# A change to a kernel

A Trainium2 kernel in Tile. Each change is traced through the code before it is run; then its result is given, and at the end why.

## The inputs

From the reference program:

~~~python
D_MODEL = 1024
BATCH = 1
SEQ = 256
DEPTH = 1
CTX_LEN = 256
GRID_W = 64
D_MIX = 1024
HEAD_DIM = 64
N_Q_HEADS = 8
N_KV_HEADS = 2
Q_PER_KV = N_Q_HEADS // N_KV_HEADS
D_ATTN = N_Q_HEADS * HEAD_DIM
D_KV = N_KV_HEADS * HEAD_DIM
N_GM_GROUPS = 8
GM_GROUP_DIM = 64
D_GM = N_GM_GROUPS * GM_GROUP_DIM
CHUNK = 128
Q_BLOCK = 128
D_IN = D_ATTN + 2 * D_KV + 2 * D_GM
ROPE_THETA = 10000.0
N_EXPERTS = 16
CAPACITY_FACTOR = 2
EXPERT_FF = 2048
EPS = 1e-6
DEPTH_2 = 2
MIX_W = 512
N_BRANCH = 4
SWA_HEADS = 8
SWA_KV_HEADS = 2
SWA_WINDOW = 128
CONV_K = 3
NSA_HEADS = 8
NSA_KV_HEADS = 2
CMP_BLOCK = 32
CMP_STRIDE = 16
CMP_HIDDEN = 256
SEL_BLOCK = 64
SEL_TOPK = 16
NSA_WINDOW = 512
RET_HEADS = 4
RET_QK_DIM = 64
RET_V_DIM = 128
RET_CHUNK = 128
ROPE_BASE = 10000.0
D_FF = 2816
SWA_Q = SWA_HEADS * HEAD_DIM
SWA_KV = SWA_KV_HEADS * HEAD_DIM
NSA_Q = NSA_HEADS * HEAD_DIM
NSA_KV = NSA_KV_HEADS * HEAD_DIM
RET_QK = RET_HEADS * RET_QK_DIM
RET_V = RET_HEADS * RET_V_DIM
def setup_inputs(seed=0):
    out = dict(first_inputs(seed))
    for name, value in second_inputs(seed + 1).items():
        if name != "x":
            out[name + "_2"] = value
    return out
def setup_inputs(seed=0):
    import zlib
    import numpy as np
    out = dict(_drawn_inputs(seed))
    spreads = {}
    factors = {'q_gain': 8.0,
     'k_gain': 8.0,
     'ffn1_norm_2': 3.608,
     'merge_gate_bias_2': 8.0,
     'swa_q_gain_2': 23.153,
     'swa_k_gain_2': 80.776,
     'swa_sinks_2': 200.0,
     'nsa_q_gain_2': 67.173,
     'nsa_k_gain_2': 65.395,
     'cmp_pos_k_2': 24.534,
     'cmp_pos_v_2': 40.875,
     'ret_norm_gain_2': 23.028,
     'ffn2_norm_2': 5.539}
    for name, (base, spread) in spreads.items():
        noise = np.random.default_rng([zlib.crc32(name.encode()), seed]).standard_normal(out[name].shape)
        drawn = base * np.exp(spread * noise) if base else spread * noise
        out[name] = __import__('jax').numpy.asarray(drawn.astype(out[name].dtype))
    for name, factor in factors.items():
        out[name] = (out[name] * factor).astype(out[name].dtype)
    return out
~~~

## The kernel

This version passes the check below. Parts that the changes do not touch are left out, as marked.

~~~python
from collections import deque
from contextlib import ExitStack, contextmanager
import numpy as np
import concourse.bacc as bacc
import concourse.bass as bass
import concourse.tile as tile
from concourse import mybir
from concourse.bass_utils import run_bass_kernel_spmd
from collections import deque
F32 = mybir.dt.float32
F32R = mybir.dt.float32r
BF16 = mybir.dt.bfloat16
# ... lines 13 to 22 left out
class Sched:
    def __init__(self):
        self.now = 0.0
        self.tasks = []
        self.n = 0
    def spawn(self, gen, prio=0):
        done = Event()
        self.n += 1
        self.tasks.append([prio, self.n, self.now, None, gen, done])
        self.tasks.sort(key=lambda t: t[:2])
        return done
    def fire(self, ev, delay=0.0):
        ev.t = self.now + delay
    def _ready(self, t):
        if t[3] is not None:
            if t[3].t is None:
# ... lines 39 to 41 left out
    def run(self):
        while self.tasks:
            best, soon = None, None
            for t in self.tasks:
                r = self._ready(t)
                if r is None:
                    continue
                if r <= self.now:
                    best = t
                    break
                soon = r if soon is None else min(soon, r)
            if best is None:
                assert soon is not None, "strands wait for each other"
                self.now = soon
# ... lines 56 to 58 left out
            except StopIteration:
                self.tasks.remove(best)
                self.fire(best[5])
                continue
            if isinstance(y, Event):
                best[3], best[2] = y, self.now
            else:
                best[3], best[2] = None, self.now + y
class Core:
    def __init__(self, ctx, tc, A):
        self.tc, self.nc, self.A = tc, tc.nc, A
        self.S = Sched()
# ... lines 71 to 82 left out
    def psum(self, **kw):
        self.n_psum += 1
        with ExitStack() as c:
            for n, b in kw.items():
                setattr(self, n, c.enter_context(self.tc.tile_pool(name=f"{n}{self.n_psum}", bufs=b, space=PSUM,
                                                                             reuse_waits="tile")))
            yield
    n_psum = 0
    def bank(self, pool=None):
        return (pool or self.acc).tile([128, 512], F32, name="bank")
    def mm(self, out, lhsT, rhs, start, stop, **kw):
        n = rhs.free_size()
        m = lhsT.free_size()
        d = rhs.dtype
        if d == F32:
            c = max(4 * n, 2 * m) / 2.4
        elif d == F32R:
            c = max(n, 2 * m) / 2.4
        else:
            c = max(n, m) / 2.4
        self.S.now += c
        return self.nc.tensor.matmul(out, lhsT, rhs, start=start, stop=stop, **kw)
# ... lines 105 to 107 left out
        self.mm(out, wh, xl, False, False)
        self.mm(out, wl, xh, False, stop)
    def tp(self, out, x):
        k = x.shape[0]
        self.S.now += 60
        self.nc.tensor.transpose(out, x, self.ident[0:k, 0:k])
    def split(self, full, hi, lo):
        self.nc.scalar.copy(hi, full)
        self.nc.vector.tensor_tensor(lo, full, hi.bitcast(F32), ALU.subtract)
    def rsqrt(self, E, out, v):
        p, n = out.shape
        t = self.sm.tile([128, 16], F32, name="rs_t")[0:p, 0:n]
        u = self.sm.tile([128, 16], F32, name="rs_u")[0:p, 0:n]
        def square():
            if n == 1 and E is self.nc.vector:
                E.scalar_tensor_tensor(t, out, v, out, ALU.mult, ALU.mult)
            else:
                E.tensor_tensor(t, out, out, ALU.mult)
                E.tensor_tensor(t, t, v, ALU.mult)
        E.tensor_scalar(out.bitcast(I32), v.bitcast(I32), -0.5, float(0x5F1FFFF9), ALU.mult, ALU.add)
        square()
        E.tensor_scalar(t, t, -0.703952253, 0.703952253 * 2.38924456, ALU.mult, ALU.add)
        E.tensor_tensor(out, out, t, ALU.mult)
        square()
        E.tensor_scalar(u, t, 0.375, -1.25, ALU.mult, ALU.add)
        E.tensor_tensor(u, u, t, ALU.mult)
# ... lines 134 to 140 stand in the diff
        self.n_dma = self.n_split = self.n_rel = 0
        self.pos = 0
        self.last_piece = {}
        self.tiles, self.rawt, self.slot = {}, {}, {}
        self.slots = deque()
# ... lines 146 to 151 stand in the diff
    def piece(self, r, idx):
        self.pieces.append((r, idx))
        self.last_piece[r] = len(self.pieces) - 1
    def plain(self, *src):
        r = self.raw(*src)
        self.piece(r, None)
    def add_slots(self, pool, n):
        self.slots.extend([pool] * n)
    def retire(self, pool):
        self.retired.add(pool)
        self.slots = deque(p for p in self.slots if p is not pool)
    def _gone(self, r):
        p = self.last_piece[r]
        return p < (self.n_rel if self.pieces[p][1] is None else self.n_split - len(self.late))
    def load(self):
        C, nc = self.C, self.C.nc
        while self.n_dma < len(self.raws) and (self.n_dma < self.RAW or self._gone(self.n_dma - self.RAW)):
            t = C.raw.tile([128, 2048], F32, name="raw", tag="raw")
            o, vs = 0, []
            for i, src in enumerate(self.raws[self.n_dma]):
                n = int(np.prod(src.shape[1:]))
# ... lines 173 to 185 stand in the diff
        while limit and self.n_split < len(self.pieces):
            r, idx = self.pieces[self.n_split]
            if r >= self.n_dma:
                if not self.late:
                    return
# ... lines 191 to 196 stand in the diff
                if len(self.slots) <= lag:
                    return
                limit -= 1
                pool = self.slots.popleft()
                self.slot[self.n_split] = pool
                s = self.rawt[r][0][idx]
                n = int(np.prod(s.shape[1:]))
                h, l = [pool.tile([128, 1024], F32R, name=x, tag=x)[:, 0:n].rearrange("p (a b) -> p a b", a=s.shape[1])
                        for x in ("wh", "wl")]
                nc.scalar.copy(h, s)
                self.tiles[self.n_split] = (h, l)
                self.finish(0)
                self.late.append((h, l, s))
            self.n_split += 1
            self.load()
    def finish(self, n):
        while len(self.late) > n:
            h, l, s = self.late.popleft()
            self.C.nc.vector.tensor_tensor(l, s, h.bitcast(F32), ALU.subtract)
    def take(self, n):
# ... lines 217 to 223 stand in the diff
    def free(self, n):
        for _ in range(n):
            pool = self.slot.pop(self.n_rel, None)
            if pool is not None and pool not in self.retired:
                self.slots.append(pool)
            self.n_rel += 1
        if not self.hold:
            self.pump()
class Ring:
    def __init__(self, C, pool, n):
        self.C, self.pool, self.n = C, pool, n
        self.src, self.tiles = [], {}
        self.n_dma = self.n_rel = self.pos = 0
    def add(self, *src):
        self.src.append(src)
    def start(self):
        self.shift = -len(self.src) % (4 + self.n)
        self.pump()
    def pump(self):
        C, nc = self.C, self.C.nc
        S = 4 + self.n
        while self.n_dma < len(self.src) and self.n_dma < self.n_rel + S:
            i = self.n_dma
            own = (i + self.shift) % S >= 4
            t = (self.pool if own else C.raw).tile([128, 2048], F32, name="ring" if own else "raw")
            vs, o = [], 0
            for d, s in self.src[i]:
                n = int(np.prod(s.shape[1:]))
                p0 = d[0] if d else 0
                v = t[p0:p0 + s.shape[0], o:o + n]
                if len(s.shape) == 3:
                    v = v.rearrange("p (a b) -> p a b", a=s.shape[1])
                nc.sync.dma_start(v, s)
                if not d or d[1]:
                    o += n
            self.tiles[i] = t
            self.n_dma += 1
    def take(self, n=1):
        p = self.pos
        self.pos += n
        assert self.n_dma >= self.pos
        return [self.tiles.pop(i) for i in range(p, p + n)]
    def free(self, n=1):
        self.n_rel += n
        self.pump()
# ... lines 269 to 294 left out
class Stage1:
    NE = 16
    def __init__(self, C, ctx, x):
        self.C = C
        nc, A = C.nc, C.A
# ... lines 300 to 345 left out
        A, R = self.C.A, self.ring
# ... lines 347 to 376 left out
        C, nc = self.C, self.C.nc
# ... lines 378 to 390 left out
    def matvec(self, g, pairs=False):
        C, nc, R = self.C, self.C.nc, self.ring
        ps = C.bank()
        n = 4 if pairs else 8
        for k in range(n):
            (w,) = R.take()
# ... lines 397 to 399 left out
            R.free()
            C.S.now -= 2500
# ... lines 402 to 406 left out
        C, nc = self.C, self.C.nc
# ... lines 408 to 421 left out
        C = self.C
# ... lines 423 to 433 left out
        C, nc = self.C, self.C.nc
# ... lines 435 to 471 left out
    def attn_job(self, b, i):
        C, nc = self.C, self.C.nc
        V = nc.vector
        sc = [C.bank(C.big) for g in range(2)]
# ... lines 476 to 478 left out
        C.S.now -= 800
        ps = []
        for g in range(2):
# ... lines 482 to 489 left out
            ps.append(p)
        yield 5000
        pT = []
        for g in range(2):
# ... lines 494 to 501 left out
            pT.append(t)
        yield 1500
        o = C.bank(C.big)
# ... lines 505 to 510 left out
    def main(self, x, first_ev, stream):
        C, nc, S, R = self.C, self.C.nc, self.C.S, self.ring
# ... lines 513 to 543 left out
        rows_done = S.spawn(rows(), 8)
        yield from self.matvec(0)
# ... lines 546 to 549 left out
        for v in range(2):
            sc = s1.tile([128, 8], F32, name=f"sc{v}")
            V.tensor_copy(sc.rearrange("p (j c) -> p j c", j=2), MT[:, 2:4, :, v])
            a.append(self.modcols(sc, 0, v))
# ... lines 554 to 562 left out
        (w,) = R.take()
        w = w.rearrange("p (k f) -> p k f", k=8)
        for u in range(2):
            for b in range(2):
                ps = C.bank()
# ... lines 568 to 572 left out
                evs.append(S.spawn(self.head_post(ps[:, 0:128], 2, b, 1, u == 0, self.kT[:, :, 256 * u + 128 * b:256 * u + 128 * b + 128]), 0))
        R.free()
        ws = [q.rearrange("p (k f) -> p k f", k=4) for q in R.take(2)]
        for b in range(2):
            ps = C.bank()
# ... lines 578 to 580 left out
            evs.append(S.spawn(self.head_post(ps, 8, b, 0, True, self.qT[:, :, bs(b)]), 0))
        R.free(2)
# ... lines 583 to 585 left out
        def worker():
            for e in list(evs):
                yield e
            while jobs:
                yield from self.attn_job(*jobs.pop(0))
            S.fire(attn_done, 1000)
        S.spawn(worker(), 1)
        vvn = t.tile([128, 2, 512], F32, name="OH", bufs=1)
        ws = [q.rearrange("p (k f) -> p k f", k=4) for q in R.take(2)]
        for b in range(2):
            ps = C.bank()
# ... lines 597 to 602 left out
        R.free(2)
        (w,) = R.take()
# ... lines 605 to 611 left out
        R.free()
        uT = self.b4([128, 4, 256])
        for i in range(2):
            (w,) = R.take()
            w = w.rearrange("p (k f) -> p k f", k=8)
            ps = C.bank().rearrange("p (a b) -> p a b", a=2)
# ... lines 618 to 622 left out
            R.free()
            nc.scalar.activation(uT[:, 2 * i:2 * i + 2], ps, AF.Gelu)
        Yg = uT
        for b in range(2):
            ps = C.bank().rearrange("p (a b) -> p a b", a=4)
# ... lines 628 to 636 left out
        yield from self.matvec(1)
# ... lines 638 to 647 left out
        p1 = S.spawn(part1(), 0)
        yield p1
        yield from self.matvec(2, True)
# ... lines 651 to 653 left out
        def part2():
# ... lines 655 to 660 left out
            a2.append(self.modcols(sc2, 1, 0))
        p2 = S.spawn(part2(), 0)
        yield attn_done
        ps = [[C.bank(C.big) for n in range(2)] for b in range(2)]
# ... lines 665 to 669 left out
        for k in range(4):
            if k % 2 == 0:
                w = kf(R.take()[0])
# ... lines 673 to 675 left out
            if k % 2:
                R.free()
        ws = [kf(q) for q in R.take(2)]
        yield p2
        a2 = a2[0]
        xh = [u1.tile([128, 2, 1024], F32R, name="h8", bufs=2) for _ in range(2)]
# ... lines 682 to 684 left out
        def second(b):
# ... lines 686 to 692 left out
            for n in range(2):
                xn.append(t.tile([128, 512], F32, name=("pT", "p")[b], bufs=2 + b))
# ... lines 695 to 705 left out
            pr = C.bank()
# ... lines 707 to 716 left out
        for b in range(2):
# ... lines 718 to 720 left out
            ev2.append(S.spawn(second(b), 0))
        R.free(2)
        yield from self.matvec(3, True)
# ... lines 724 to 736 left out
        ps2 = C.bank()
        C.mm(ps2, self.sel[:, 2], self.M, True, True)
        nc.scalar.copy(gt2, ps2)
        y = [[C.bank(C.big) for n in range(2)] for b in range(2)]
# ... lines 741 to 752 left out
        pos = s1.tile([128, 2, 16], F32, name="pos")
        V.tensor_scalar(pos, mask, -1000.0, 1000.0, ALU.mult, ALU.add)
        V.tensor_tensor(pos.rearrange("p b e -> p (b e)"), pos.rearrange("p b e -> p (b e)"), cnt[:, 0:32], ALU.add)
        OHr = t.tile([128, 2, 16, 32], F32R, name="OH", bufs=1)
        for b in range(2):
            V.tensor_tensor(OHr[:, b], self.slot[:, None, :].to_broadcast([128, 16, 32]),
                            pos[:, b][:, :, None].to_broadcast([128, 16, 32]), ALU.is_equal)
        OH = OHr.bitcast(F32)
        xe = []
        for k in range(8):
            if k % 4 == 0:
                xe.append(self.h8([128, 4, 512]))
            ps = C.bank()
# ... lines 766 to 773 left out
        for e in range(self.NE):
            A = []
            for w3 in range(2):
                ps = C.bank()
                for k in range(8):
                    (w,) = R.take()
# ... lines 780 to 782 left out
                    R.free()
                A.append(ps)
# ... lines 785 to 801 left out
            if e == self.NE - 1:
                stream.load()
            for r in range(4):
                ws = [kf(q) for q in R.take(2)]
# ... lines 806 to 809 left out
                        C.mm(Y[32 * q:32 * q + 32], hT[:, ft % 4, 32 * (ft // 4):32 * (ft // 4) + 32],
                             ws[half][:, i, 512 * n:512 * n + 512], r + i == 0, r == 3 and i == 1)
                R.free(2)
            ys = t.tile([128, 512], F32, name="xn")
            V.tensor_tensor(ys, Y, gt2, ALU.mult)
            for b in range(2):
                for n in range(2):
                    ro = slice(64 * n, 64 * n + 64)
                    C.mm(y[b][n], GT[ro, bs(b)], ys[ro], False, e == self.NE - 1)
            yield 0
        for b in range(2):
            v2 = [C.sm.tile([128, 2], F32, name="ss2") for _ in range(2)]
            for n in range(2):
                c = slice(512 * n, 512 * n + 512)
                V.tensor_tensor(x[:, b, c], y[b][n], gfin[:, c], ALU.mult)
                for i, src in enumerate((x[:, b, c], y[b][n])):
                    junk = t.tile([128, 512], F32, name="xn")
                    nc.scalar.activation(junk, src, AF.Square, accum_out=v2[i][:, n:n + 1])
            vs = []
            for i in range(2):
                v = C.sm.tile([128, 1], F32, name=f"fin{i}")
                V.tensor_scalar(v, v2[i][:, 0:1], v2[i][:, 1:2], 1.0 / 1024, ALU.add, ALU.mult)
                vs.append(v)
            m2, m1 = vs
            V.tensor_scalar(m1, m1, EPS, None, ALU.add)
# ... lines 835 to 841 stand in the diff
    f = np.float32
    i = np.arange(128)
    k = {}
    k["k_ident"] = np.eye(128, dtype=f)
    k["k_identb"] = np.eye(128).astype(ml_dtypes.bfloat16)
    causal = np.where(i[None, :] <= i[:, None], 0.0, NEG)
    prev = np.where(i[None, :] > i[:, None], 0.0, NEG)
    n = np.arange(16)
    cmp_ = []
    for b in range(2):
        ok = (n[None, :] < 15) & (16 * n[None, :] + 31 <= b * 128 + i[:, None])
        cmp_.append(np.where(ok, 0.0, NEG))
    k["k_mask"] = np.concatenate([causal, prev] + cmp_, 1).astype(ml_dtypes.bfloat16)
    inv = (f(10000.0) ** (-np.arange(32, dtype=f) / f(32))).astype(f)
    ang = (np.arange(256, dtype=f)[:, None] * inv[None, :]).astype(f)
    cs = np.stack([np.cos(ang), np.sin(ang)], 1).astype(f)
    k["k_rot2"] = np.ascontiguousarray(cs.reshape(2, 128, 64).transpose(1, 0, 2)).reshape(128, 128)
    lg = np.log(1.0 - 2.0 ** (-5.0 - np.arange(4)))
    d0 = (np.arange(256)[None, :] - i[:, None]).astype(np.float64)
    dec = np.stack([np.where(d0 >= 0, np.exp(d0 * lg[h]), 0.0) * 0.125 for h in range(4)], 1)
    k["k_dec"] = dec.astype(f).reshape(128, 1024)
    return k
class Stage2:
    TAIL = 5
    def __init__(self, C, ctx):
        self.C = C
        nc, A = C.nc, C.A
        cst = ctx.enter_context(C.tc.tile_pool(name="cst2", bufs=1))
# ... lines 870 to 879 left out
        C, nc, A = self.C, self.C.nc, self.C.A
# ... lines 881 to 910 left out
        W.add_slots(ctx.enter_context(self.C.tc.tile_pool(name="whl", bufs=6, side="right", reuse_waits="tile")), 6)
    def begin(self, ctx, W):
        C, nc, A = self.C, self.C.nc, self.C.A
        self.W = W
        P = lambda n, b, **kw: ctx.enter_context(C.tc.tile_pool(name=n, bufs=b, reuse_waits="tile", **kw))
        cst = P("cst2b", 1)
        C.htp, C.wk = P("htp", 1), P("wk", 2)
        self.dec = cst.tile([128, 4, 256], F32, name="dec")
        self.cmpB = cst.tile([128, 2, 16, 32], F32, name="cmpB")
    def open_more(self):
        C = self.C
# ... lines 922 to 927 left out
        C = self.C
# ... lines 929 to 934 left out
        self.C = C
        A = C.A
# ... lines 937 to 975 left out
                W.piece(r, (a, slice(3 * j, 3 * j + 3)))
            r = W.raw(win[768:1024, c0:c0 + w].rearrange("(k p) f -> p k f", p=128))
            W.piece(r, (a, slice(0, 2)))
    def plan_t(self, W, win, c0):
        r = W.raw(win[:, c0:c0 + 256].rearrange("(k p) f -> p k f", p=128))
        for j in range(2):
            W.piece(r, (slice(None), slice(None), slice(j * 128, j * 128 + 128)))
    def plan_branch(self, W, l, n):
        A = self.C.A
        win, wb = A["w_in_2"][l], A["w_branch_2"][l, n]
        a = slice(None)
        for d4 in range(2):
            wc = wb[:, d4 * 512:d4 * 512 + 512]
            if n in (0, 2):
                wc = wc.rearrange("(g k d) f -> g d k f", g=2, d=64)
                B = W.raw(wc[0], wc[1])
            else:
                B = W.raw(wc.rearrange("(k p) f -> p k f", p=128))
            for d2 in range(2):
                c0 = 5144 + n * 1024 + d4 * 512 + d2 * 256
                G = W.raw(win[:, c0:c0 + 256].rearrange("(k p) f -> p k f", p=128))
                W.piece(B, (a, a, slice(d2 * 256, d2 * 256 + 256)))
                for j in range(2):
                    W.piece(G, (a, a, slice(j * 128, j * 128 + 128)))
    def plan_mix(self, W, l):
# ... lines 1001 to 1012 stand in the diff
        self.plan_branch(W, l, 2)
        for i in range(2):
            for c0 in (768, 1792, 1280):
                self.plan_t(W, win, c0 + 256 * i)
        self.plan_branch(W, l, 3)
        self.plan_branch(W, l, 1)
        wo = A["w_out_2"][l]
        for i in range(4):
            r = W.raw(wo[256 * i:256 * i + 256].rearrange("(k p) f -> p k f", p=128))
            for j in range(2):
                W.piece(r, (slice(None), slice(j, j + 1)))
    def new_h(self):
        C = self.C
        return (C.htp.tile([128, 8, 256], F32R, name="hh"), C.htp.tile([128, 8, 256], F32R, name="hl"))
    def norm_blk(self, x, b, gain, h, stats=None):
        C, nc = self.C, self.C.nc
        V = nc.vector
        self.W.hold = True
        r = C.sm.tile([128, 1], F32, name="rstd")
        if stats:
            C.rsqrt(V, r, stats[1])
        else:
            v2 = C.sm.tile([128, 2], F32, name="ss2")
            for n in range(2):
                junk = C.wk.tile([128, 512], F32, name="xn", tag="xn", bufs=3)
# ... lines 1038 to 1043 left out
        for n in range(2):
            xn = C.wk.tile([128, 512], F32, name="xn", tag="xn", bufs=3)
            V.tensor_scalar(xn, x[:, b, n * 512:n * 512 + 512], r, None, ALU.mult)
            xs.append(xn)
# ... lines 1048 to 1057 left out
        self.W.hold = False
# ... lines 1059 to 1063 left out
    def ffn(self, x, h, ev, after, retire=False):
        C, nc, W, S = self.C, self.C.nc, self.W, self.C.S
        V = nc.vector
        hid = [None] * 11
        down = [[C.bank(C.big) for n in range(2)] for b in range(2)]
# ... lines 1069 to 1081 left out
        ws = W.take(8)
# ... lines 1083 to 1094 left out
        for b in range(2):
            yield ev[b]
            o = slice(b * 128, b * 128 + 128)
            for c in range(2):
                ps = C.bank()
                for i in range(4):
# ... lines 1101 to 1104 left out
                    if b:
                        W.free(1)
                    yield 0
                done.append(S.spawn(first(ps, b, c), 0))
        for f in range(4, 22):
            ps = C.bank()
            for i in range(2):
                (w,) = W.take(1)
# ... lines 1113 to 1116 left out
                W.free(1)
# ... lines 1118 to 1123 left out
            if f - 4 < 22 - self.TAIL:
                (w,) = W.take(1)
# ... lines 1126 to 1128 left out
                W.free(1)
# ... lines 1130 to 1133 left out
        ws = W.take(22 - f0)
        for blk in range(2):
            for i in range(22 - f0):
                dn(f0 + i, blk, ws[i])
                if blk:
                    W.free(1)
# ... lines 1140 to 1146 left out
        C = self.C
# ... lines 1148 to 1151 left out
    def nchunk(self, h, width, post):
        C, W = self.C, self.W
        pss = [C.bank() for b in range(2)]
        parts = [(0, 256), (256, 256)] if width == 512 else [(0, width)]
        for c0, w in parts:
            ks = self.KS[w]
            ws = W.take(len(ks))
            for b in range(2):
                for p, k in zip(ws, ks):
                    self.nmm(h, p, pss[b][:, c0:c0 + w], b, w, k)
                    if b:
                        W.free(1)
# ... lines 1164 to 1166 left out
    def tchunk(self, h, post):
        C, W = self.C, self.W
        ps = C.bank().rearrange("p (a b) -> p a b", a=2)
        for j in range(2):
            (w,) = W.take(1)
# ... lines 1172 to 1175 left out
            W.free(1)
        post(ps)
    def head_rstd(self, x, n):
        C, nc = self.C, self.C.nc
# ... lines 1180 to 1190 left out
    def q_post(self, ps, b, qT):
        C, nc = self.C, self.C.nc
# ... lines 1193 to 1195 left out
        r = yield from self.head_rstd(x, 8)
# ... lines 1197 to 1204 left out
    def k_post(self, ps, b, kT, gain):
        C, nc = self.C, self.C.nc
        kn = C.wk.tile([128, 2, 64], F32, name="kn")
        nc.scalar.copy(kn.rearrange("p g d -> p (g d)"), ps)
        r = yield from self.head_rstd(kn.rearrange("p g d -> p (g d)"), 2)
# ... lines 1210 to 1215 left out
    def softmax(self, ss, p, nsink=None, factor=None, clamp=False):
        C, nc = self.C, self.C.nc
# ... lines 1218 to 1225 left out
        if nsink is not None:
# ... lines 1227 to 1236 left out
        if nsink is not None:
# ... lines 1238 to 1247 left out
        if factor is not None:
# ... lines 1249 to 1255 left out
        C, nc = self.C, self.C.nc
# ... lines 1257 to 1268 left out
    def pipe(self, items):
        S = self.C.S
        def strand(scores, turn, values):
            p = yield from scores()
# ... lines 1273 to 1275 left out
            yield from values(t)
        done = []
        for j, it in enumerate(items):
            if j > 1:
                yield done[j - 2]
            done.append(S.spawn(strand(*it), 2))
# ... lines 1282 to 1285 left out
        return self.C.wk.tile([128, 512], F32, name="p", bufs=3)
# ... lines 1287 to 1290 left out
    def swa_items(self, l, qT, kT, v, Y):
        C, items = self.C, []
        ns = self.nsink[:, l].rearrange("p (g i) -> p g i", g=2)
        M0, M1 = self.mask[:, 0:128], self.mask[:, 128:256]
        def item(b, ii):
            L = 128 * (b + 1)
            R = len(ii)
            def scores():
                sc = [C.bank(C.att) for g in range(2)]
# ... lines 1300 to 1310 left out
                yield from self.softmax([t[:, 0:R * L].rearrange("p (r k) -> p r k", r=R) for t in sc],
                                        p.rearrange("p (g r k) -> p g r k", g=2, r=R), nsink=ns[:, :, ii[0]:ii[0] + R])
                return p
            def values(pT):
                for j, i in enumerate(ii):
                    o = C.bank(C.att)
# ... lines 1317 to 1320 left out
                    C.S.now -= 213 * (b + 1)
                    yield from self.y_out(o, Y, i, b)
            return scores, lambda p: self.turn(p, 4), values
        for ii in ((0, 1), (2, 3)):
            items.append(item(0, ii))
        for i in range(4):
            items.append(item(1, (i,)))
        return items
    def cmp_items(self, qT, kcT, gt, pcT):
        C, items = self.C, []
        def item(b):
            def scores():
                sc = [C.bank(C.att) for g in range(2)]
# ... lines 1334 to 1339 left out
                yield from self.softmax([t[:, 0:64].rearrange("p (r k) -> p r k", r=4) for t in sc], self.pc[b][:, :, :, 0:16],
                                        factor=gt[:, b].rearrange("p (g i) c -> p g i c", g=2)[:, :, :, 0], clamp=True)
            def turn(_):
                self.transp(self.pc[b].rearrange("p a b c -> p (a b c)"), 2, pcT[b])
            return scores, turn, lambda _: iter(())
        return [item(b) for b in range(2)]
    def nsa_items(self, qT, kT, v, gt, vc, pcT, Y):
        C, items = self.C, []
        M0 = self.mask[:, 0:128]
        outs = {}
        def item(b, i, ww):
# ... lines 1351 to 1353 left out
            def scores():
                sc = [C.bank(C.att) for g in range(2)]
# ... lines 1356 to 1364 left out
                yield from self.softmax(s, p.rearrange("p (g r k) -> p g r k", g=2, r=R), factor=f)
                return p
            def values(pT):
                if w0 == 0:
                    outs[b, i] = C.bank(C.att)
# ... lines 1370 to 1375 left out
                C.S.now -= 213 * R * (b + 1)
                if ww[-1] == 1:
# ... lines 1378 to 1381 left out
                    yield from self.y_out(outs.pop((b, i)), Y, i, b)
                yield 0
            return scores, lambda p: self.turn(p, 4), values
        for i in range(4):
            items.append(item(0, i, (0, 1)))
        for i in range(4):
            for w in range(2):
                items.append(item(1, i, (w,)))
        return items
    def compress(self, l, kk, kcT, vc):
        C, nc, A = self.C, self.C.nc, self.C.A
# ... lines 1393 to 1398 left out
        for kv in range(2):
            for g in range(2):
                src = kk[:, 2 * kv + g].rearrange("p (n s) -> p n s", s=16)
                for half in range(2):
                    V.tensor_tensor(
                        self.cmpB[:, kv, 8 * half:8 * half + 8, 16 * g:16 * g + 15].rearrange("p a n -> p n a"),
                        src[:, half:half + 15, 0:16:2],
                        cols[:, 72 + 16 * kv + 8 * half:80 + 16 * kv + 8 * half][:, None, :].to_broadcast([128, 15, 8]),
                        ALU.add)
        C.S.fire(self.ev_B, 3000)
        yield self.ev_hid
        ps = self.hid_ps
# ... lines 1411 to 1433 left out
        ps = C.bank(C.att)
        for c in range(2):
            C.mm(ps[0:32, 0:64], hT[:, c, 0], w2[:, 0, c], c == 0, c == 1)
        kn = C.wk.tile([32, 2, 64], F32, name="kcn", bufs=1)
        for d in range(2):
            nc.scalar.copy(kn[:, d], ps[0:32, 0:64])
        ps = C.bank(C.att)
        for g in range(2):
            if g:
                rep(1)
                yield 1500
            for c in range(2):
                C.mm(ps[:, 64 * g:64 * g + 64], hv[:, c].rearrange("p a b -> p (a b)"), w2[:, 1, c], c == 0, c == 1)
        nc.scalar.copy(vc.rearrange("p g d -> p (g d)"), ps[:, 0:128])
        sq = C.wk.tile([32, 64], F32, name="kcsq", bufs=1)
        v1 = C.sm.tile([32, 1], F32, name="kcv")
        nc.scalar.activation(sq, kn[:, 0], AF.Square, accum_out=v1)
        yield 1000
        E = nc.gpsimd
        E.tensor_scalar(v1, v1, 1.0 / 64, EPS, ALU.mult, ALU.add)
        r = C.sm.tile([32, 1], F32, name="kcr")
        C.rsqrt(E, r, v1)
        E.tensor_scalar(kn, kn, r, None, ALU.mult)
        yield 3000
        tp = C.tr.tile([128, 512], F32, name="tr")
# ... lines 1459 to 1477 stand in the diff
        rs = []
        cos = self.rot[:, b, 0][:, None, :].to_broadcast([128, 8, 32])
        sin = self.rot[:, b, 1][:, None, :].to_broadcast([128, 8, 32])
        src = ps.rearrange("p (h e d) -> p h e d", e=2, d=32)
        rr = C.wk.tile([128, 8, 2, 32], F32, name="qn")
        t1 = C.wk.tile([128, 512], F32, name="sq")[:, 0:256].rearrange("p (h d) -> p h d", d=32)
        V.tensor_tensor(rr[:, :, 0], src[:, :, 0], cos, ALU.mult)
        V.tensor_tensor(t1, src[:, :, 1], sin, ALU.mult)
        V.tensor_tensor(rr[:, :, 0], rr[:, :, 0], t1, ALU.subtract)
        V.tensor_tensor(rr[:, :, 1], src[:, :, 0], sin, ALU.mult)
        t2 = C.wk.tile([128, 512], F32, name="sq")[:, 0:256].rearrange("p (h d) -> p h d", d=32)
        V.tensor_tensor(t2, src[:, :, 1], cos, ALU.mult)
        V.tensor_tensor(rr[:, :, 1], rr[:, :, 1], t2, ALU.add)
        yield 6000
        tp = C.tr.tile([128, 512], F32, name="tr")
        flat = rr.rearrange("p h e d -> p (h e d)")
        for i in range(4):
            C.tp(tp[:, i * 128:i * 128 + 128], flat[:, i * 128:i * 128 + 128])
        nc.scalar.copy(qkT[:, :, b * 128:b * 128 + 128], tp.rearrange("p (w t) -> p w t", w=4))
        yield 1000
    def ret_job(self, l, qkT, v, sg, Y, evs):
        C, nc = self.C, self.C.nc
        V = nc.vector
        cols = self.cols[l]
        for e in evs:
            yield e
        att = []
        for h in range(4):
            ro = slice(64 * (h % 2), 64 * (h % 2) + 64)
            kT, qT = qkT[ro, 2 + h // 2], qkT[ro, h // 2]
            ps = C.bank(C.att)
# ... lines 1509 to 1513 left out
            att.append(a)
# ... lines 1515 to 1517 left out
        for b in range(2):
            ps = C.bank(C.att).rearrange("p (a b) -> p a b", a=4)
            for h in range(4):
                e = slice(128 * h, 128 * h + 128)
                if b == 0:
                    C.mm(ps[:, h], att[h][:, 0:128], v[:, 0, e], True, True)
                else:
                    C.mm(ps[:, h], att[h][:, 128:256], v[:, 0, e], True, False)
                    C.mm(ps[:, h], att[h][:, 256:384], v[:, 1, e], False, True)
# ... lines 1527 to 1560 left out
    def m4(self, dtype=F32):
        return self.mx.tile([128, 4, 256], dtype, name="m4", bufs=4)
    def mix(self, x, l, h, ev, after):
        C, nc, A, S, W = self.C, self.C.nc, self.C.A, self.C.S, self.W
        V = nc.vector
        cols = self.cols[l]
        mx = self.mx
        self.ev_kk, self.ev_B, self.ev_hid = Event(), Event(), Event()
        self.pc = [mx.tile([128, 2, 4, 32], F32, name=f"pc{b}") for b in range(2)]
        for b in range(2):
            nc.gpsimd.memset(self.pc[b][:, :, :, 16:32], 0.0)
        self.chv = mx.tile([128, 2, 4, 32], F32, name="chv")
        nc.gpsimd.memset(self.chv[:, :, :, 16:32], 0.0)
        self.cw2 = mx.tile([128, 2, 2, 64], F32, name="cw2")
        qTa, qTc, kk = self.m4(), self.m4(), self.m4()
        nc.gpsimd.memset(kk[64:128, :, 255:256], 0.0)
        kT = mx.tile([128, 2, 256], F32, name="nkT")
        v = mx.tile([128, 2, 2, 128], F32, name="nv")
        gt = mx.tile([128, 2, 8, 3], F32, name="gt")
        kcT = mx.tile([128, 32], F32, name="kcT")
        vc = mx.tile([128, 2, 64], F32, name="vc")
        pcT = [mx.tile([128, 2, 128], F32, name=f"pcT{b}") for b in range(2)]
        kTa = mx.tile([128, 256], F32, name="akT")
        va = mx.tile([128, 2, 128], F32, name="av")
        cdone = S.spawn(self.compress(l, kk, kcT, vc), 1)
        evs = []
        post = lambda gen: evs.append(S.spawn(gen, 0))
        def strand(waits, gen):
            def g():
                for e in waits:
                    yield e
                yield from gen()
            return S.spawn(g(), 2)
# ... lines 1594 to 1596 left out
        ws = W.take(6)
        ks = self.KS[256] * 3
        for b in range(2):
            yield ev[b]
            ps = [C.bank() for _ in range(2)]
            for i in range(6):
                c0 = 256 if i // 2 == 1 else 0
                self.nmm(h, ws[i], ps[i // 4][:, c0:c0 + 256], b, 256, ks[i])
                if b:
                    W.free(1)
# ... lines 1607 to 1612 left out
        swa = strand(list(evs), lambda: self.pipe(self.swa_items(l, qTa, kTa, va, Ya)))
        evs = []
        post = lambda gen: evs.append(S.spawn(gen, 0))
        def kc_post(ps, b):
            n = C.wk.tile([128, 4, 2, 64], F32, name="qn")
            nc.scalar.copy(n, ps[:, 0:256].rearrange("p (a d) -> p a d", d=64)[:, :, None, :].to_broadcast([128, 4, 2, 64]))
            yield 3000
            t = C.tr.tile([128, 512], F32, name="tr")
            for i in range(4):
                C.tp(t[:, i * 128:i * 128 + 128], n[:, i].rearrange("p a d -> p (a d)"))
            t4 = t.rearrange("p (a t) -> p a t", a=4)
            V.tensor_copy(kk[0:64, :, b * 128:b * 128 + 128], t4[0:64])
            if b == 0:
                nc.scalar.copy(kk[64:128, :, 0:127], t4[64:128, :, 1:128])
            else:
                nc.scalar.copy(kk[64:128, :, 127:255], t4[64:128])
                S.fire(self.ev_kk, 500)
            yield 1000
        def post_ks(ps, b):
            nc.scalar.copy(v[:, b, 0], ps[:, 128:256])
            post(self.k_post(ps[:, 0:128], b, kT[:, 0], cols[:, 148:149]))
        def post_kw(ps, b):
            nc.scalar.copy(v[:, b, 1], ps[:, 128:256])
            g = gt[:, b].rearrange("p a b -> p (a b)")
            nc.scalar.activation(g, ps[:, 256:280], AF.Tanh, scale=0.5)
            nc.gpsimd.tensor_scalar(g, g, 0.5, 0.5, ALU.mult, ALU.add)
# ... lines 1639 to 1653 stand in the diff
        macc = self.ysp.tile([128, 8, 256], F32, name="macc", bufs=1)
        yield from self.branch(h, 0, Ya, macc, cols, True)
        yield nsa
        sg = self.m4()
        for i in range(2):
            def post_dg(ps):
                t = C.wk.tile([128, 512], F32, name="sq")
                p2 = ps.rearrange("p a b -> p (a b)")
                nc.scalar.activation(t, p2, AF.Tanh, scale=0.5)
                V.scalar_tensor_tensor(sg[:, 2 * i:2 * i + 2].rearrange("p a b -> p (a b)"), t, 1.0, p2,
                                       ALU.add, ALU.mult)
            yield from self.tchunk(h, post_dg)
        Yd = self.new_Y()
        ret = S.spawn(self.ret_job(l, rqk, rv, sg, Yd, list(evs)), 2)
        yield from self.branch(h, 2, Yc, macc, cols, False)
        yield ret
        Yb = self.new_Y()
        for i in range(2):
            z = C.wk.tile([128, 2, 258], F32, name="u2", bufs=4)
            bx = C.wk.tile([128, 2, 258], F32, name="u2", bufs=4)
            yb = C.wk.tile([128, 2, 258], F32, name="u2", bufs=4)
            nc.gpsimd.memset(z[:, :, 0:2], 0.0)
            yield from self.tchunk(h, lambda ps: nc.scalar.copy(bx[:, :, 0:256], ps))
            yield from self.tchunk(h, lambda ps: V.tensor_tensor(z[:, :, 2:258], ps, bx[:, :, 0:256], ALU.mult))
            for t in range(2):
                w = lambda k: cols[:, 60 + 4 * k + 2 * i + t:61 + 4 * k + 2 * i + t]
# ... lines 1680 to 1686 left out
            yield from self.tchunk(h, post_bb)
        yield from self.branch(h, 3, Yd, macc, cols, False)
        yield from self.branch(h, 1, Yb, macc, cols, False, True)
# ... lines 1690 to 1693 left out
        ps = [[C.bank((C.acc, C.att)[n]) for n in range(2)] for b in range(2)]
# ... lines 1695 to 1699 left out
        for k in range(K0):
            (w,) = W.take(1)
# ... lines 1702 to 1704 left out
            W.free(1)
        ws = W.take(8 - K0)
        for b in range(2):
            for k in range(K0, 8):
                out(k, b, ws[k - K0])
                if b:
                    W.free(1)
# ... lines 1712 to 1716 left out
    def branch(self, h, n, Y, macc, cols, first, last=False):
        C, nc, W = self.C, self.C.nc, self.W
# ... lines 1719 to 1721 left out
        for d2 in range(4):
            (wb,) = W.take(1)
            for j in range(2):
                dt = 2 * d2 + j
                (wg,) = W.take(1)
                ps = C.bank().rearrange("p (a b) -> p a b", a=2)
# ... lines 1728 to 1735 left out
                W.free(1 + j)
                g = C.wk.tile([128, 256], F32, name="gate")
                nc.scalar.activation(g, ps[:, 0], AF.Tanh, scale=0.5, bias=cols[:, 110 + 8 * n + dt:111 + 8 * n + dt])
                a = macc[:, dt]
                if first:
                    V.scalar_tensor_tensor(a, g, 1.0, ps[:, 1], ALU.add, ALU.mult)
                else:
                    V.scalar_tensor_tensor(g, g, 1.0, ps[:, 1], ALU.add, ALU.mult)
                    V.tensor_tensor(a, a, g, ALU.add)
                if last:
                    if dt % 4 == 0:
                        self.mhl.append((self.m4(F32R), self.m4(F32R)))
                    mh, ml = [t[:, dt % 4] for t in self.mhl[-1]]
                    nc.scalar.activation(mh, a, AF.Copy, scale=0.5)
                    V.scalar_tensor_tensor(ml, a, 0.5, mh.bitcast(F32), ALU.mult, ALU.subtract)
    def main(self, x, first_ev):
        C, S = self.C, self.C.S
        def norm_strand(b, gain, h, e, stats):
            def g():
                yield from self.norm_blk(x, b, gain, h, stats)
                S.fire(e[b])
            return g()
        def norms(gain):
            h, e = [], [Event(), Event()]
            def after(b, stats=None):
                if not h:
                    h.extend(self.new_h())
                S.spawn(norm_strand(b, gain, h, e, stats), 0)
# ... lines 1764 to 1775 stand in the diff
        self.open_more()
        C.nc.gpsimd.dma_start(self.dec.rearrange("p a b -> p (a b)"), C.A["k_dec"])
        C.nc.gpsimd.memset(self.cmpB, 0.0)
        pool = lambda n, b: C.tc.tile_pool(name=n, bufs=b, reuse_waits="tile")
        for l in range(2):
            c = self.cols[l]
# ... lines 1782 to 1788 stand in the diff
                if l == 0:
                    after, h2, e2 = norms(self.cols[1][:, 0:8])
                else:
                    after, h2, e2 = self.final, None, None
                yield from self.ffn(x, h, e, after)
            h, e = h2, e2
        self.more.close()
def two_blocks(ctx, tc, A, out):
    nc = tc.nc
    C = Core(ctx, tc, A)
    x = C.xp.tile([128, 2, 1024], F32, name="x")
    ev = [Event(), Event()]
    def final(b):
        nc.sync.dma_start(out[0, 128 * b:128 * b + 128], x[:, b])
    stream = Stream(C)
    Stage2.plan(C, stream)
    with ExitStack() as c0:
        S2 = Stage2(C, c0)
        S2.final = final
        with ExitStack() as c1:
            S1 = Stage1(C, c1, x)
            def after_early():
                S2.open_pieces(c0, stream)
                C.S.spawn(S2.columns(S1.s1), 0)
            S1.after_early = after_early
# ... lines 1814 to 1816 left out
            with C.psum(acc=2, big=4):
                C.S.spawn(S1.main(x, ev, stream), 9)
                C.S.run()
        with ExitStack() as c2:
            S2.begin(c2, stream)
            C.S.spawn(S2.main(x, ev), 9)
# ... lines 1823 to 1825 left out
_INS = ['x', 'c', 'ctx', 'c_ctx', 'w_mod', 'b_mod', 'g_mix', 'g_ffn', 'w_in', 'q_gain', 'k_gain', 'v_gain', 'w_s',
        'b_s', 'w_out', 'w_router', 'w1', 'w3', 'w2', 'g_final', 'ffn1_norm_2', 'ffn1_w_gate_2', 'ffn1_w_up_2',
        'ffn1_w_down_2', 'mix_norm_2', 'w_in_2', 'merge_gate_bias_2', 'swa_q_gain_2', 'swa_k_gain_2', 'swa_sinks_2',
        'conv_w_2', 'nsa_q_gain_2', 'nsa_k_gain_2', 'cmp_pos_k_2', 'cmp_pos_v_2', 'cmp_wk1_2', 'cmp_wk2_2',
        'cmp_wv1_2', 'cmp_wv2_2', 'ret_norm_gain_2', 'w_branch_2', 'w_out_2', 'ffn2_norm_2', 'ffn2_w_gate_2',
        'ffn2_w_up_2', 'ffn2_w_down_2']
def kernel(**inputs):
    nc = bacc.Bacc("TRN2", target_bir_lowering=False, num_devices=1)
    arrays, A = {}, {}
    feed = {n: np.ascontiguousarray(inputs[n]) for n in _INS}
    feed.update(consts())
    for name, a in feed.items():
        arrays[f"in_{name}_dram"] = a
        A[name] = nc.dram_tensor(f"in_{name}_dram", a.shape, mybir.dt.from_np(a.dtype), kind="ExternalInput").ap()
# ... lines 1840 to 1845 left out
~~~

## The check

Each version is built for the chip and then run in the instruction-level simulator with its race detector on. The run must end, and the outputs must be finite and agree with the reference within bounds. A version can fail by a data race, a semaphore race, a deadlock, NaN or inf, wrong values, a read of memory that it has not written, or a refusal by the build. The simulator fills memory that was never written with NaN and refuses most reads of bytes that still belong to an earlier tile. Tile gives a tile its slot at its first write; tiles of one tag take their slots in the order in which the code first writes them, while other ready work may be reordered; a deadlock over slots is found when the kernel is built. The race detector takes semaphore waits and drains, with what follows from them, as order. Queue order serves between TensorE's matmuls and transposes, except in the row-tile case below; on another engine it does not order a compute instruction's write after an earlier compute instruction's read, whatever the distance. It also counts as data races, when nothing orders them, two engines on one PSUM bank and 32-partition quadrant, reads included; two matmuls from different row tiles of one tiling mode into one bank and quadrant; and two Pool instructions in which different Q7 cores both read or both write the same 16 partitions, the cores being counted from each operand's start partition. A wait on an engine's compute instruction covers its earlier compute instructions. Most reads of SBUF or PSUM bytes last written under another tensor's name are refused, padding included.

## Change 1, to the kernel above

~~~diff
--- before.py
+++ after.py
@@ -134,7 +134,7 @@
         E.tensor_scalar(u, u, 1.875, None, ALU.add)
         E.tensor_tensor(out, out, u, ALU.mult)
 class Stream:
-    RAW, LAG = 4, 1
+    RAW, LAG, DMA = 4, 1, 2900
     def __init__(self, C):
         self.C = C
         self.raws, self.pieces = [], []
@@ -146,6 +146,7 @@
         self.retired = set()
         self.hold = False
         self.late = deque()
+        self.t_dma, self.due = 0.0, {}
     def raw(self, *src):
         self.raws.append(src)
         return len(self.raws) - 1
@@ -173,13 +174,21 @@
                 v = t[:, o:o + n].rearrange("p (a b) -> p a b", a=src.shape[1])
                 if src.shape[0] == 64:
                     nc.sync.dma_start(v[64 * i:64 * i + 64], src)
+                    o += i * n
                 else:
                     nc.sync.dma_start(v, src)
                     o += n
                 vs.append(v)
             self.rawt[self.n_dma] = vs
+            self.t_dma = max(self.t_dma, C.S.now) + self.DMA * o / 2048
+            self.due[self.n_dma] = self.t_dma + 2000
             self.n_dma += 1
-    def pump(self, limit=2, lag=None):
+    def feed(self):
+        while self.n_split < len(self.pieces):
+            if not self.hold:
+                self.pump()
+            yield 500
+    def pump(self, limit=2, lag=None, force=False):
         C, nc = self.C, self.C.nc
         self.load()
         lag = self.LAG if lag is None else lag
@@ -191,6 +200,8 @@
                 self.finish(0)
                 self.load()
                 continue
+            if self.due[r] > C.S.now and not force:
+                return
             if idx is None:
                 self.tiles[self.n_split] = self.rawt[r]
             else:
@@ -217,7 +228,7 @@
         p = self.pos
         self.pos += n
         if self.n_split < self.pos:
-            self.pump(self.pos - self.n_split, 0)
+            self.pump(self.pos - self.n_split, 0, True)
         self.finish(min(len(self.late), self.n_split - self.pos))
         assert self.n_split >= self.pos, ("ring of pieces too short", self.n_split, self.pos, self.n_dma, len(self.slots), self.n_rel)
         return [self.tiles.pop(i) for i in range(p, p + n)]
@@ -835,7 +846,7 @@
             V.scalar_tensor_tensor(m2, m1, EPS, m2, ALU.mult, ALU.add)
             self.stats.append((m1, m2))
             if b == 0:
-                stream.pump(2)
+                stream.pump(2, force=True)
             S.fire(first_ev[b])
 def consts2():
     import ml_dtypes
@@ -1001,12 +1012,11 @@
         A = self.C.A
         win = A["w_in_2"][l]
         N = lambda c0, w: self.plan_n(W, win, c0, w)
+        cw = [A[n][l].rearrange("(a p) f -> p a f", p=128) for n in ("cmp_wk1_2", "cmp_wv1_2")]
+        cmp_ = lambda a: W.plain(*[w[:, 4 * a:4 * a + 4] for w in cw])
         N(0, 512), N(512, 256), N(2816, 256), N(2304, 512)
-        cw = [A[n][l].rearrange("(a p) f -> p a f", p=128) for n in ("cmp_wk1_2", "cmp_wv1_2")]
-        for a in range(4):
-            W.plain(*[w[:, 4 * a:4 * a + 4] for w in cw])
-        N(3072, 256), N(3328, 280)
-        N(3608, 512), N(4120, 512)
+        N(3072, 256), cmp_(0), N(3328, 280), cmp_(1)
+        N(3608, 512), cmp_(2), cmp_(3), N(4120, 512)
         self.plan_branch(W, l, 0)
         for i in range(2):
             self.plan_t(W, win, 4632 + 256 * i)
@@ -1459,19 +1469,20 @@
         C.tp(tp[:, 0:32], kn.rearrange("p a d -> p (a d)"))
         V.tensor_scalar(kcT, tp[:, 0:32], cols[:, 147:148], None, ALU.mult)
         yield 500
-    def compress_mm(self):
+    def compress_mm(self, j):
         C, W = self.C, self.W
         yield self.ev_B
-        self.hid_ps = C.bank()
-        for j in range(4):
-            (w,) = W.take(1)
-            for a in range(4):
-                for kv in range(2):
-                    C.mm(self.hid_ps[32 * kv:32 * kv + 32, 0:256], self.cmpB[:, kv, 4 * j + a], w[kv][:, a],
-                         j + a == 0, j == 3 and a == 3)
-            W.free(1)
-            yield 0
-        C.S.fire(self.ev_hid)
+        if j == 0:
+            self.hid_ps = C.bank(C.hidp)
+        (w,) = W.take(1)
+        for a in range(4):
+            for kv in range(2):
+                C.mm(self.hid_ps[32 * kv:32 * kv + 32, 0:256], self.cmpB[:, kv, 4 * j + a], w[kv][:, a],
+                     j + a == 0, j == 3 and a == 3)
+        W.free(1)
+        yield 0
+        if j == 3:
+            C.S.fire(self.ev_hid)
     def ret_rot(self, ps, b, which, qkT):
         C, nc = self.C, self.C.nc
         V = nc.vector
@@ -1639,15 +1650,18 @@
             post(self.k_post(ps[:, 0:128], b, kT[:, 1], cols[:, 149:150]))
         yield from self.nchunk(h, 256, lambda ps, b: post(kc_post(ps, b)))
         yield from self.nchunk(h, 512, lambda ps, b: post(self.q_post(ps, b, qTc)))
-        yield from self.compress_mm()
         yield from self.nchunk(h, 256, post_ks)
+        yield from self.compress_mm(0)
         yield from self.nchunk(h, 280, post_kw)
+        yield from self.compress_mm(1)
         Yc = self.new_Y()
         nsa = strand(list(evs) + [cdone, swa], lambda: self.pipe(
             self.cmp_items(qTc, kcT, gt, pcT) + self.nsa_items(qTc, kT, v, gt, vc, pcT, Yc)))
         rqk = self.m4()
         evs = []
         yield from self.nchunk(h, 512, lambda ps, b: evs.append(S.spawn(self.ret_rot(ps, b, None, rqk), 0)))
+        yield from self.compress_mm(2)
+        yield from self.compress_mm(3)
         yield swa
         rv = self.m4().rearrange("p a b -> p (a b)").rearrange("p (a b) -> p a b", a=2)
         yield from self.nchunk(h, 512, lambda ps, b: nc.scalar.copy(rv[:, b], ps))
@@ -1764,12 +1778,13 @@
             return after, h, e
         after, h, e = norms(self.cols[0][:, 0:8])
         W = self.W
+        S.spawn(W.feed(), 3)
         yield first_ev[0]
         after(0, self.stats[0])
         yield 100
-        W.pump(2)
+        W.pump(2, force=True)
         yield e[0]
-        W.pump(2, 0)
+        W.pump(2, 0, True)
         yield first_ev[1]
         after(1, self.stats[1])
         yield 100
@@ -1782,7 +1797,7 @@
             with pool(f"hidA{l}", 5) as C.hid, C.psum(acc=2, big=4):
                 after, h2, e2 = norms(c[:, 8:16])
                 yield from self.ffn(x, h, e, after, True)
-            with pool(f"mx{l}", 1) as self.mx, C.psum(acc=2, att=4):
+            with pool(f"mx{l}", 1) as self.mx, C.psum(acc=2, att=3, hidp=1):
                 after, h, e = norms(c[:, 16:24])
                 yield from self.mix(x, l, h2, e2, after)
             with pool(f"hidB{l}", 5) as C.hid, C.psum(acc=2, big=4):
~~~

### Trace

1. The hunks in order.
   - `Stream`: adds constant `DMA = 2900`.
   - `__init__`: adds `t_dma` and `due`.
   - `load`: `o += i * n` in the 64-row branch, and `due[n_dma]` recorded.
   - New generator `feed`; `pump` gains `force` and an early return on `due[r] > now`.
   - `take`: its pump is forced.
   - End of Stage 1: `stream.pump(2, force=True)`.
   - `plan_mix`: the four `cmp_` plain raws move between the 3072, 3328, 3608 and 4120 chunks.
   - `compress_mm(j)`: one quarter per call, with bank from `C.hidp`.
   - `mix`: the four calls are spread out.
   - `main`: `feed` is spawned at priority 3, and two pumps are forced.
   - PSUM: `att=4` becomes `att=3, hidp=1`.

2. `load`. Does `o += i * n` move the second half of a 64-row raw? `wc[0], wc[1]` each have shape [64, 4, 512], so n = 2048. For i=0, `v = t[:, 0:2048]`, the DMA goes to partitions 0-63, and o += 0. For i=1, v is again columns 0:2048, the DMA goes to 64-127, then o = 2048. Both views are as before; o is then used only in `self.DMA * o / 2048`. No byte written changes.

3. `due[r]` lookup. `pump` reads `self.due[r]` after the block that begins `if r >= self.n_dma:`, which ends in return or continue. So r < n_dma there, and `load` filled the entry in the same trip that set `rawt`. No missing key.

4. Can the early return starve a `take`? `take` calls `self.pump(self.pos - self.n_split, 0, True)`, so the new return is never taken there. The other old limits remain: a raw must be loaded and a slot free. `free` may now leave pieces unsplit, so fewer slots are occupied ahead, never more. For `take(5)` at the tail of `ffn` (22 - f0 if f0 is 17), the `whl` pool alone has 6 slots, and lag 0 needs only one free per piece. `take(6)` at the start of `mix` with six slots also fits, since everything earlier has been freed in order. The assert in `take` is not approached more closely than before.

5. `feed`. `pump` contains no yield, so `feed` cannot enter a pump half done. `if not self.hold` respects the norm strands. It ends when `n_split == len(pieces)`, which the last forced `take` guarantees. Each trip yields 500 and `pump` does not move `now`, so between trips the main strand at priority 9 is chosen as ready. It does not starve anything.

6. Could `feed` put a piece in a pool that is about to close? `retire` removes that pool from `slots`, and `free` does not return it. Splitting ahead is bounded by `len(self.slots) <= lag` with the same LAG of 1. The old code pumped up to two pieces on each `free`, and so could already reach that bound; the new code cannot get further ahead. The lines where `ffn` retires are left out. The bound is the same, though no printed line shows the closing point.

7. Order of pieces against order of takes. The plan is now (0,512), (512,256), (2816,256), (2304,512), (3072,256), cmp0, (3328,280), cmp1, (3608,512), cmp2, cmp3, (4120,512). The takes are: six pieces for the first 768 columns, then `kc_post` 256, `q_post` 512, `post_ks` 256, `compress_mm(0)`, `post_kw` 280, `compress_mm(1)`, `ret_rot` 512, `compress_mm(2)`, `compress_mm(3)`, rv 512. The tuples evaluate left to right. They match one for one, in both layers.

8. Raw ring with plains. Name the 3072 raw r; cmp0 is r+1; the 280 columns use r+2 and r+3; cmp1 is r+4; 3608 uses r+5 and r+6; cmp2 is r+7, cmp3 r+8. Loading r+5 needs cmp0 gone, which means `p < n_rel`: `compress_mm(0)` has done `W.free(1)` before. Loading r+8 needs cmp1 released, done by `compress_mm(1)`. The 4120 raws, r+9 and r+10, need r+5 and r+6 split, done by their chunk. Each plain's matmuls are emitted before its free, so the later DMA into that raw tile is ordered behind them.

9. The accumulation in `hid_ps`. First write: j=0, a=0, kv=0 with start True on partitions 0-31, then kv=1 on 32-63. j=1 and j=2 have start False; j=3, a=3 stops. Between the calls, chunk matmuls write `acc` banks. Could their start clear these bits? The Trainium skill (PSUM) says a starting matmul clears one 2 KiB bank over the quadrants written; `hidp` is a bank of its own, and kv 0 and 1 are different quadrants. K is 128 for both, so only column tiles differ. The sum survives. Only `compress` reads it, after `ev_hid`, fired at j == 3.

10. Events. `compress_mm(0)` waits `ev_B`, fired by `compress` once cmpB is built after the kc posts, all spawned earlier. `ev_hid` now fires after the rqk chunk. `nsa` waits `cdone`, spawned strands let main proceed, and main waits first for `swa`, which does not depend on `cdone`. `yield nsa` comes after `compress_mm(3)`. No circle. `m4` with 4 slots: qTa, qTc, kk, rqk; rv takes a released one, kk's or qTa's, after `yield swa`; kk's readers do not need rv.

11. PSUM space. acc 2 + att 3 + hidp 1 = 6, the same as 2 + 4 and as acc 2 + big 4 elsewhere. `hidp` becomes `C.hidp`, distinct from `C.hid`; `setattr` makes it before `mix` runs.

12. Three `att` banks: can slots deadlock? Scores take two banks, freed by the softmax, which needs no further `att` bank in the printed lines. In `nsa_items`, `outs[b, i]` is held from w=0 values to w=1 values. Index j is (1,i,0) and j+1 is (1,i,1). Item j+2 starts after `done[j]`, when outs is written and item j+1's scores are already spawned. Banks: outs 1 + item j+1's scores 2 = 3. Item j+2's scores wait for the softmax of j+1, not for its values; then outs 1 + 2 = 3 again. The values of j+1 write into the held bank and `y_out` empties it. If outs for i+1 is written first, two are held, but item j+3 needs `done[j+1]`, so no score pair has to find room before the first is released. It fits exactly, with no spare.

13. `compress` alongside `swa`. Its second `ps` is held over `yield 1500` between g=0 and g=1; two banks remain, and one item's score pair fits. An `o` bank is filled completely when taken and released by a read that needs no later `att` bank. `ret_job` in its printed lines holds one at a time; the output stage takes two from `att` and two from `acc`. The bodies of `rep`, `softmax` and `y_out` are left out, so a bank taken inside them is not excluded by print.

14. Reuse and races. A rotated bank is rewritten only after its reader, which waited for its matmuls, so row tiles of different items meet through that wait. No new instruction runs on Pool. Memory touched by the moved matmuls is cmpB, written under its own name before `ev_B`, with the next layer's write tracked as a later access.

15. Weighing. No fault found. The riskiest new point is the third-bank limit in `att`, closed by `yield done[j - 2]` in `pipe`, which keeps one outs and one score pair as the need; next is the order of the plains, closed by the match in step 7. What remains is a slot deadlock in lines not shown. The forecast is a pass.

Verdict before the run: it passes the check (chance of passing: 82 in 100).

### Result

The version read memory that it had not written, or went out of bounds.

~~~text
RuntimeError: Attempt to read data for sbuf tensor wl_7351 (id: 1210) accessed memory that's potentially conflicting with
  - wl_6909 (line 215, 
~~~

## Trying a fix

A read of `wl_7351` met bytes recorded for `wl_6909`; the message is cut after that tile's "line 215", which in the failing file is the `pool.tile` line of `pump`. A low half is written only by `finish`. `take` spares `n_split - pos` late entries, assuming the entry in `late` is piece `n_split - 1`. A plain piece advances `n_split` without `finish(0)`. With split piece p late and plain p+1 passed, `take` through p computes min(1, 1) = 1, so the matmul reads an unwritten `l`. Formerly the pump likely ran on to a split piece; now plains follow split chunks singly and the `due` return can stop there. `_gone` slips likewise: p < p+2-1 holds while the subtraction still needs the raw. Finishing in the plain branch restores the assumption for both.

~~~diff
--- before.py
+++ after.py
@@ -204,4 +204,5 @@
                 return
             if idx is None:
+                self.finish(0)
                 self.tiles[self.n_split] = self.rawt[r]
             else:
~~~

After the patch `late` is either empty or holds exactly piece `n_split - 1`, so `take` leaves only an untaken low half pending and `_gone` never frees a raw early. The subtraction merely moves earlier, in the same order, into a slot already reserved. No tile or bank is added. The remaining risk is a fault hidden until now: three `att` banks beside `compress`, or a pool closing in left-out lines. A pass is likelier than not. Chance of passing: 80 in 100.

The patched version passed the check.

The pass, not run on a chip, bears out the patch as a cure; that early `_gone` did harm is unproven. Only deferring a subtract past a plain is lost. "ran on to a split piece" is inexact: `finish(0)` came at an unloaded raw. "singly" is false: `cmp_(2), cmp_(3)` are adjacent. "a slot already reserved" is false: `l` gets its slot at its first write. `take` and `_gone` still count positions.

## Why change 1 failed

The rule comes from the message and from code order: a low half must be written before the matmuls that read it, and `take` can count pieces ahead only if the late piece is the newest one.

In the kernel before the change the four plains sat together and filled `RAW = 4`, so the next raw could not load and the branch `if r >= self.n_dma:` reached `finish(0)`.

A chip would multiply by another piece's low half: wrong terms, size not run.

The trace in hindsight. No step visited `finish` or the `late` queue. Step 4 examined the forced pump and the assert in `take` and skipped the line between them, `self.finish(min(len(self.late), self.n_split - self.pos))`. Step 7 found that plan and takes "match one for one" and took order as sufficient.

Step 6 holds only for pieces that take a slot: a piece with `idx is None` takes none and does not lower `limit`, so `n_split` can pass it with a late piece behind.

Step 8 is incomplete. It treats a split raw as gone once its chunk is split, but `self.n_split - len(self.late)` is right only if the late piece is the newest one (harm from this was not run alone).

One trip that splits a piece, passes a plain and then returns at a loaded split piece, because of `due` or for want of a slot, would have shown the fault; a trip that also splits that third piece calls `finish(0)` and hides it. Step 15 is false in calling the order of the plains closed by step 7 and in leaving only a slot deadlock open; the patched version met no such deadlock.

To carry over. When a change interleaves pieces that skip a deferred write with pieces that need it, run the counter that flushes the deferred write by hand with a skipping piece just ahead of the one taken. Check also which early return now leaves the write pending.
